# A change to a kernel

A Trainium2 kernel in raw Bass. Each change is traced through the code before it is run; then its result is given, and at the end why.

## The inputs

From the reference program:

~~~python
D_MODEL = 1024
BATCH = 1
SEQ = 128
DEPTH = 1
DEC_BATCH = 1
DEC_SEQ = 1024
PAST_LEN = 128
F32 = jnp.float32
GRID_W = 64
EPS = 1e-6
NEG = -1e30
M_HEADS = 4
M_WIDTH = D_MODEL // 2
M_DH = M_WIDTH // M_HEADS
M_CHUNK = 64
A_HEADS = 8
A_KV = 2
A_REP = A_HEADS // A_KV
A_DH = (D_MODEL // 2) // A_HEADS
WINDOW = 128
BLOCK = 128
ROPE_BASE = 10000.0
IN_SIZES = (M_WIDTH, M_WIDTH, M_WIDTH, M_WIDTH, 4 * M_HEADS, A_HEADS * A_DH, A_KV * A_DH, A_KV * A_DH)
IN_COLS = 4 * M_WIDTH + 4 * M_HEADS + (A_HEADS + 2 * A_KV) * A_DH
N_KEYS = 128
N_EXPERTS = N_KEYS * N_KEYS
P_HEADS = 8
P_DKEY = 256
P_HALF = P_DKEY // 2
P_TOPK = 16
P_TOKBLK = 128
kernel_name = 'hybrid_mlstm_swa_peer_diffusion_step'
_drawn_inputs = setup_inputs
def setup_inputs(seed: int = 0) -> dict:
    key = jax.random.key(seed)
    ks = jax.random.split(key, 28)
    def nrm(k, shape, s=1.0):
        return (s * jax.random.normal(k, shape)).astype(F32)
    gate_base = jnp.tile(jnp.repeat(jnp.array([0.0, 3.0], F32), M_HEADS), 2)
    return {
        'x_prompt': nrm(ks[0], (BATCH, SEQ, D_MODEL)),
        'x_sample': nrm(ks[1], (DEC_BATCH, DEC_SEQ, D_MODEL)),
        'c': nrm(ks[2], (DEC_BATCH, D_MODEL)),
        'cache_attn_k': nrm(ks[3], (DEC_BATCH, DEPTH, PAST_LEN, A_KV, A_DH)),
        'cache_attn_v': nrm(ks[4], (DEC_BATCH, DEPTH, PAST_LEN, A_KV, A_DH)),
        'state_mlstm_C': nrm(ks[5], (DEC_BATCH, DEPTH, 2, M_HEADS, M_DH, M_DH)),
        'state_mlstm_n': nrm(ks[6], (DEC_BATCH, DEPTH, 2, M_HEADS, M_DH)),
        'state_mlstm_m': nrm(ks[7], (DEC_BATCH, DEPTH, 2, M_HEADS)),
        'c_ctx': nrm(ks[8], (D_MODEL,)),
        'w_ada': nrm(ks[9], (DEPTH, D_MODEL, 6 * D_MODEL), D_MODEL ** -0.5),
        'b_ada': nrm(ks[10], (DEPTH, 6 * D_MODEL), 0.01),
        'norm1_g': 1.0 + nrm(ks[11], (DEPTH, D_MODEL), 0.05),
        'norm2_g': 1.0 + nrm(ks[12], (DEPTH, D_MODEL), 0.05),
        'w_in': nrm(ks[13], (DEPTH, D_MODEL, IN_COLS), D_MODEL ** -0.5),
        'b_gates': gate_base + nrm(ks[14], (DEPTH, 4 * M_HEADS), 0.5),
        'mh_norm_g': 1.0 + nrm(ks[15], (DEPTH, M_WIDTH), 0.05),
        'q_norm_g': 1.0 + nrm(ks[16], (DEPTH, A_DH), 0.05),
        'k_norm_g': 1.0 + nrm(ks[17], (DEPTH, A_DH), 0.05),
        'sink_logits': nrm(ks[18], (DEPTH, A_HEADS)),
        'w_out': nrm(ks[19], (DEPTH, D_MODEL, D_MODEL), D_MODEL ** -0.5),
        'peer_w_q': nrm(ks[20], (DEPTH, D_MODEL, P_HEADS * P_DKEY), D_MODEL ** -0.5),
        'peer_sub_a': nrm(ks[21], (DEPTH, N_KEYS, P_HALF), P_HALF ** -0.5),
        'peer_sub_b': nrm(ks[22], (DEPTH, N_KEYS, P_HALF), P_HALF ** -0.5),
        'peer_u': nrm(ks[23], (DEPTH, N_EXPERTS, D_MODEL), D_MODEL ** -0.5),
        'peer_v': nrm(ks[24], (DEPTH, N_EXPERTS, D_MODEL), P_HEADS ** -0.5),
    }
def setup_inputs(seed=0):
    import zlib
    import numpy as np
    out = dict(_drawn_inputs(seed))
    spreads = {}
    factors = {'state_mlstm_C': 5.638,
     'state_mlstm_n': 8.0,
     'state_mlstm_m': 8.0,
     'mh_norm_g': 3.198,
     'q_norm_g': 7.988,
     'sink_logits': 44.354}
    for name, (base, spread) in spreads.items():
        noise = np.random.default_rng([zlib.crc32(name.encode()), seed]).standard_normal(out[name].shape)
        drawn = base * np.exp(spread * noise) if base else spread * noise
        out[name] = __import__('jax').numpy.asarray(drawn.astype(out[name].dtype))
    for name, factor in factors.items():
        out[name] = (out[name] * factor).astype(out[name].dtype)
    return out
~~~

## The kernel

This version passes the check below. Parts that the changes do not touch are left out, as marked.

~~~python
from contextlib import ExitStack
from itertools import chain, repeat
import numpy as np
import concourse.bass as bass
from concourse import mybir
ALU = mybir.AluOpType
ACT = mybir.ActivationFunctionType
AX = mybir.AxisListType
F32 = mybir.dt.float32
U32 = mybir.dt.uint32
P = 128
D = 1024
KD = D // P
TILES = 9
COND = 2
MH, MW = 4, 512
AH, AKV, ADH = 8, 2, 64
QKH = AH + AKV
PH, TOPK = 8, 16
SLOTS = PH * TOPK
GROUP = 8
NSIDE = 2 * PH
# ... lines 23 to 31 left out
class Count:
    def __init__(self, eng, sem, per=0, t=0, tick=None):
        self.eng, self.sem, self.base, self.k, self.tick = eng, sem, t * per, 0, tick
    def link(self, ins):
        self.k += 1
        ins.then_inc(self.sem, 1)
        self.eng.wait_ge(self.sem, self.base + self.k)
        if self.tick is not None:
            self.eng.sem_inc(self.tick, 1)
def conditioning(nc, g, io):
# ... lines 42 to 44 left out
    with ExitStack() as ctx:
        def sb(name, shape, dt=F32):
            return ctx.enter_context(nc.sbuf_tensor(name, shape, dt))
        def sem(name):
            return ctx.enter_context(nc.semaphore(name))
# ... lines 50 to 57 left out
        ss = sb("ada_ss", [P, TILES])
# ... lines 59 to 78 left out
        with nc.Block() as block:
            @block.sync
            def _(sp):
# ... lines 82 to 93 left out
            def _(act):
# ... lines 95 to 97 left out
                act.activation(silu[:], cond[:], ACT.Exp, scale=-1.0).then_inc(s_exp, 1)
                for i in range(TILES):
                    act.wait_ge(s_x[i % 2], 16 * (i // 2 + 1))
                    act.activation(sq[:], xt[:, i % 2, :], ACT.Square, accum_out=ss[:, i:i + 1]).then_inc(s_sq, 1)
# ... lines 102 to 107 left out
            def _(pool):
# ... lines 109 to 125 left out
            def _(pe):
# ... lines 127 to 154 left out
            def _(dve):
# ... lines 156 to 160 left out
                dve.tensor_tensor(silu[:], silu[:], cond[:], ALU.mult).then_inc(s_silu, 1)
                for j in range(RING):
                    dve.sem_inc(s_free[j], 1)
                with dve.Fori(0, NCH // RING) as r:
                    for j in range(RING):
                        dve.wait_ge(s_mm, r * RING + (j + 1))
                        o = r * (RING * CH) + j * CH
                        dve.tensor_tensor(mod[:, bass.ds(o, CH)], acc[j][0:COND, :], mod[:, bass.ds(o, CH)],
                                          ALU.add).then_inc(s_free[j], 1)
                dve.wait_ge(s_sq, TILES)
                dve.tensor_scalar(g.rstd[:], ss[:], 1.0 / D, EPS, ALU.mult, ALU.add).then_inc(s_ms, 1)
# ... lines 172 to 187 left out
def project_in(nc, g, io):
    with ExitStack() as ctx:
        def sb(name, shape, dt=F32):
            return ctx.enter_context(nc.sbuf_tensor(name, shape, dt))
        def sem(name):
            return ctx.enter_context(nc.semaphore(name))
        def psum(name):
            return ctx.enter_context(nc.psum_tensor(name, [P, 512], F32))
# ... lines 196 to 198 left out
        heads = sb("in_heads", [P, QKH * ADH + AKV * ADH + 4 * MH])
# ... lines 200 to 205 left out
        gates = sb("in_gates", [P, P])
# ... lines 207 to 224 left out
        s_mid = sem("in_dve_chain")
# ... lines 226 to 241 left out
        with nc.Block() as block:
            @block.sync
            def _(sp):
# ... lines 245 to 257 left out
            def _(pool):
                pool.memset(gates[:], 0.0).then_inc(s_small, 1)
                def tile(t):
                    pool.wait_ge(s_x, t * 16 + 16)
                    pool.tensor_tensor(xn[:], xn[:], g.rstd[:, bass.ds(t, 1)].to_broadcast([P, D]),
                                       ALU.mult).then_inc(s_xn, 1)
                    pool.wait_ge(s_normed, t + 1)
                    pool.sem_inc(g.s_tick, 1)
                    src = heads[:, 0:QKH * ADH].rearrange("p (h s c) -> p h s c", s=2, c=ADH // 4)
                    dst = turned[:].rearrange("p (h s c) -> p h s c", s=2, c=ADH // 4)
                    pool.tensor_copy(dst[:, :, 0, :], src[:, :, 1, :])
                    pool.tensor_copy(dst[:, :, 1, :], src[:, :, 0, :]).then_inc(s_swap, 1)
# ... lines 270 to 273 left out
            def _(pe):
                pe.wait_ge(g.s_w_in, 16 * KD)
                def tile(t, first=False):
# ... lines 277 to 312 left out
                    pe.transpose(akTp[:, 2 * P:3 * P], gates[:], g.ident[:]).then_inc(s_attT, 1)
# ... lines 314 to 317 left out
            def _(act):
                def tile(t, cnd, first=False):
                    act.wait_ge(s_xT, t + 1)
                    if not first:
                        act.wait_ge(s_z, t * 6)
                    for k in range(4, KD):
                        last = act.activation(hT[:, k, :], xTp[1][:, (k - 4) * P:(k - 3) * P], ACT.Identity,
                                              bias=g.shift[:, 0, k, cnd:cnd + 1], scale=g.scale[:, 0, k, cnd:cnd + 1])
                    last.then_inc(s_hT1, 1)
                    act.wait_ge(s_rt_in, t + 1)
                    act.activation(rms[:], rms[:], ACT.Sqrt).then_inc(s_rt, 1)
                    act.wait_ge(s_z, t * 6 + 3)
                    if not first:
                        act.wait_ge(s_qkT, t * 2)
                        act.wait_ge(s_kv_out, t * 16)
                    act.activation(q[:], zp[2][:], ACT.Copy, scale=float(P) ** -0.5).then_inc(s_za, 1)
                    act.wait_ge(s_z, t * 6 + 4)
                    act.activation(kv[:, 0:MW], zp[0][:], ACT.Copy).then_inc(s_za, 1)
                    act.wait_ge(s_z, t * 6 + 5)
                    act.activation(kv[:, MW:2 * MW], zp[1][:], ACT.Copy).then_inc(s_za, 1)
                    act.wait_ge(s_z, t * 6 + 6)
                    act.activation(g.mo[:, t, :], zp[2][:], ACT.Copy).then_inc(s_za, 1)
                    act.wait_ge(s_za, t * 4 + 3)
                    act.dma_start(g.kv_dram[t], kv[:]).then_inc(s_kv_out, 16)
                    if not first:
                        act.wait_ge(s_qkT_out, t * 16)
                        act.wait_ge(s_aqT_out, t * 16)
                    for i in range(2):
                        act.wait_ge(s_qkT, t * 2 + (i + 1))
                        act.activation(qkT[:, i * MW:(i + 1) * MW], xTp[i][:], ACT.Copy).then_inc(s_qkTe, 1)
                    act.wait_ge(s_qkTe, t * 2 + 2)
                    act.dma_start(g.qkT_dram[t], qkT[:]).then_inc(s_qkT_out, 16)
                    act.wait_ge(s_attT, t + 1)
                    act.activation(aqT[:], aqTp[:], ACT.Copy).then_inc(s_aqTe, 1)
                    act.wait_ge(s_aqTe, t + 1)
                    act.dma_start(g.aqT_dram[t], aqT[:]).then_inc(s_aqT_out, 16)
# ... lines 354 to 360 left out
            def _(dve):
# ... lines 362 to 365 left out
                def tile(t, cnd, first=False):
# ... lines 367 to 379 left out
                    dve.tensor_copy(heads[:, 0:NQ], zp[0][:]).then_inc(s_zd, 1)
                    dve.wait_ge(s_z, t * 6 + 2)
                    dve.tensor_copy(heads[:, NQ:NQ + REST], zp[1][:, 0:REST]).then_inc(s_zd, 1)
# ... lines 383 to 386 left out
                    dve.tensor_scalar(rms[:], rms[:], 1.0 / ADH, EPS, ALU.mult, ALU.add).then_inc(s_rt_in, 1)
# ... lines 388 to 390 left out
                    dve.tensor_tensor(heads[:, 0:NK], heads[:, 0:NK], g10[:], ALU.mult).then_inc(s_normed, 1)
                    dve.wait_ge(s_normed, t + 1)
                    if first:
                        dve.tensor_copy(g.new_kv[:], heads[:, NQ:NQ + 2 * AKV * ADH]).then_inc(g.s_new_kv, 1)
# ... lines 395 to 409 left out
                    dve.tensor_tensor(gv, heads[:, NK + AKV * ADH:].rearrange("p (a r) -> p a r", a=4),
                                      bg[:].rearrange("p (a r) -> p a r", a=4), ALU.add).then_inc(s_att, 1)
# ... lines 412 to 419 left out
def mlstm(nc, g, io):
    ROW = TILES * P
    with ExitStack() as ctx:
        def sb(name, shape, dt=F32):
            return ctx.enter_context(nc.sbuf_tensor(name, shape, dt))
        def sem(name):
            return ctx.enter_context(nc.semaphore(name))
        def psum(name, shape):
            return ctx.enter_context(nc.psum_tensor(name, shape, F32))
# ... lines 429 to 476 left out
        s_mid = sem("ml_dve_chain")
# ... lines 478 to 480 left out
        with nc.Block() as block:
# ... lines 482 to 484 left out
            def _(sp):
# ... lines 486 to 488 left out
                def load(t, first=False):
                    for d in range(2):
                        ti = tiles(t)[d]
                        if not first:
                            sp.wait_ge(s_o, t * 4 - 2 + 2 * d)
                            sp.wait_ge(s_gk, t * 2 - 1 + d)
                            sp.sem_inc(g.s_tick, 1)
# ... lines 496 to 510 left out
            def _(act):
                for d in range(2):
                    act.wait_ge(s_dve, 2 + d)
                    act.activation(cum[d][:], cum[d][:], ACT.Exp, scale=-1.0).then_inc(s_exp, 1)
                    act.wait_ge(s_exp, d + 1)
                    act.activation(cum[d][:], cum[d][:], ACT.Ln, bias=1.0).then_inc(s_ln, 1)
                def step(t, first=False):
                    for d in range(2):
# ... lines 519 to 525 left out
                        act.activation(cols[d][:, 4, :], misc[:, P:P + MH], ACT.Exp).then_inc(s_cols, 1)
# ... lines 527 to 542 left out
            def _(pool):
# ... lines 544 to 548 left out
                def step(t, first=False):
                    for d in range(2):
                        u = t * 2 + d
                        if not first:
                            pool.wait_ge(s_col, u - 1)
                            pool.sem_inc(g.s_tick, 1)
                        pool.tensor_copy(rfix[d][:], rows[d][:, bass.ds(tiles(t)[d] * P, P)]).then_inc(s_r, 1)
                    for d in range(2):
# ... lines 557 to 561 left out
                        pool.tensor_tensor(gk[d][:], kk[d][:], cols[d][:, 3, :].unsqueeze(2).to_broadcast([P, MH, P]),
                                           ALU.mult).then_inc(s_gk, 1)
# ... lines 564 to 567 left out
            def _(pe):
# ... lines 569 to 626 left out
            def _(dve):
# ... lines 628 to 638 left out
                for d in range(2):
# ... lines 640 to 666 left out
                    dve.tensor_tensor(chunks(rows[d][96:96 + MH, :]), chunks(rows[d][0:MH, :]), last_negM,
                                      ALU.add).then_inc(s_rows, 1)
                def step(t, state, first=False):
                    for d in range(2):
# ... lines 671 to 677 left out
                        dve.tensor_tensor(sT[d][:], qkP[:], ew[d][:], ALU.mult).then_inc(s_s, 1)
                        for p in range(2):
                            dve.wait_ge(s_c, u * 2 + (p + 1))
                            dve.wait_ge(s_cols, u + 1)
                            for j in range(2):
                                h = 2 * p + j
                                dve.scalar_tensor_tensor(state[d][:, h, :], state[d][:, h, :], cols[d][:, 4, h:h + 1],
                                                         cP[:, j, 0:C1], ALU.mult, ALU.add).then_inc(s_cn, 1)
# ... lines 686 to 688 left out
                            dve.tensor_tensor(nv, nv, oP[p][:, :, 0:C1], ALU.add).then_inc(s_n, 1)
# ... lines 690 to 693 left out
                        dve.tensor_tensor(g.h_dir[d][:, ti, :].rearrange("p (h n) -> p h n", h=MH), num[d][:, :, 0:P],
                                          den[d][:].unsqueeze(2).to_broadcast([P, MH, P]), ALU.mult).then_inc(s_h, 1)
# ... lines 696 to 698 left out
def attend(nc, g, io):
    with ExitStack() as ctx:
        def sb(name, shape, dt=F32):
            return ctx.enter_context(nc.sbuf_tensor(name, shape, dt))
        def sem(name):
            return ctx.enter_context(nc.semaphore(name))
        def psum(name):
            return ctx.enter_context(nc.psum_tensor(name, [P, 512], F32))
# ... lines 707 to 730 left out
        ss = sb("at_ss", [P, 1])
# ... lines 732 to 780 left out
        def interleave(t, front, tail):
            work = iter(()) if isinstance(t, int) and t == 0 else tail
# ... lines 783 to 792 left out
        with nc.Block() as block:
            @block.sync
            def _(sp):
# ... lines 796 to 816 left out
            def _(pool):
                pool.wait_ge(s_small, 64)
                def tile(t, first=False):
                    c = Count(pool, s_pool, POOLS, t)
                    if not first:
                        pool.wait_ge(s_mixm, t)
                        pool.wait_ge(s_sc, t * AH)
                    pool.tensor_copy(kw[:], g.akT[:, :, bass.ds(t * P, 3 * P)]).then_inc(s_kw, 1)
                    c.link(pool.tensor_tensor(hs[:], g.h_dir[0][:, t, :], g.h_dir[1][:, t, :], ALU.add))
                    pool.tensor_tensor(hq[:], hs[:], hs[:], ALU.mult).then_inc(s_hs, 1)
                    pool.wait_ge(s_hr, t + 1)
                    hv = hs[:].rearrange("p (h n) -> p h n", h=MH)
                    c.link(pool.tensor_tensor(hv, hv, hr[:].unsqueeze(2).to_broadcast([P, MH, P]), ALU.mult))
                    c.link(pool.tensor_tensor(hs[:], hs[:], mhg[:], ALU.mult))
                    if not first:
                        pool.wait_ge(s_mT, t)
                    pool.tensor_tensor(mix[:, 0:MW], hs[:], sg[:], ALU.mult).then_inc(s_mixm, 1)
# ... lines 834 to 837 left out
            def _(pe):
                def front(t, work):
# ... lines 840 to 849 left out
                    def turn(h):
                        pe.wait_ge(s_p, t * AH + (h + 1))
                        if not (first and h < 2):
                            pe.wait_ge(s_pT, t * AH + (h - 1))
                        for j in range(4):
                            mm = pe.transpose(tP[h % 2][:, j * P:(j + 1) * P], p[h % 2][:, j * P:(j + 1) * P], g.ident[:])
                        mm.then_inc(s_pTp, 1)
# ... lines 857 to 869 left out
                    for h in range(AH):
# ... lines 871 to 875 left out
                        if h in (0, 1, 2, 6):
                            next(work, None)
                    values(AH - 1)
                def tail(t, cnd):
                    first = isinstance(t, int) and t == 0
# ... lines 881 to 885 left out
                    for k in range(KD):
# ... lines 887 to 889 left out
                    if first:
                        pe.wait_ge(s_wo, 16 * KD)
                    pe.wait_ge(s_mTa, t + 1)
                    pe.wait_ge(s_mTd, t + 1)
                    for half in range(2):
                        for k in range(KD):
                            mm = pe.matmul(uP[2 - 2 * half][:], mixT[:, k, :], w_out[:, k, half * 512:(half + 1) * 512],
                                           start=(k == 0), stop=(k == KD - 1))
# ... lines 898 to 900 left out
                    for k in range(KD):
# ... lines 902 to 906 left out
                    for k in range(KD):
# ... lines 908 to 912 left out
            def _(act):
                def front(t, work):
                    first = isinstance(t, int) and t == 0
                    if not first:
                        act.wait_ge(s_mixm, t)
                    act.activation(sg[:], g.mo[:, t, :], ACT.Exp, scale=-1.0).then_inc(s_sge, 1)
                    def weigh(h):
# ... lines 920 to 922 left out
                        act.activation(p[h % 2][:], s[h % 2][:], ACT.Exp, bias=nmx[:, h:h + 1],
                                       accum_out=rs[:, h:h + 1]).then_inc(s_p, 1)
                    weigh(0)
                    for h in range(AH):
# ... lines 927 to 932 left out
                        if h in (0, 4, 5):
                            next(work, None)
# ... lines 935 to 938 left out
                    act.activation(es[:], es[:], ACT.Exp).then_inc(s_es, 1)
                def tail(t, cnd):
                    first = isinstance(t, int) and t == 0
# ... lines 942 to 947 left out
                    act.activation(xn[:], x1[:], ACT.Square, accum_out=ss[:]).then_inc(s_sq, 1)
                    yield
                    act.wait_ge(s_ms, t + 1)
                    act.activation(ss[:], ss[:], ACT.Sqrt).then_inc(s_rt, 1)
                    yield
                    act.wait_ge(s_xT, t + 1)
                    for k in range(4, KD):
                        last = act.activation(h2T[:, k, :], uP[2][:, (k - 4) * P:(k - 3) * P], ACT.Identity,
                                              bias=g.shift[:, 1, k, cnd:cnd + 1], scale=g.scale[:, 1, k, cnd:cnd + 1])
# ... lines 957 to 968 left out
            def _(dve):
                def front(t, work):
                    first = isinstance(t, int) and t == 0
                    c = Count(dve, s_front, FRONT, t)
                    dve.wait_ge(s_hs, t + 1)
                    c.link(dve.tensor_reduce(hr[:], hq[:].rearrange("p (h n) -> p h n", h=MH), AX.X, ALU.add))
                    dve.tensor_scalar(hr[:], hr[:], 1.0 / P, EPS, ALU.mult, ALU.add).then_inc(s_hm, 1)
                    dve.wait_ge(s_q, t * 32 + 32)
                    for h in range(AH):
# ... lines 978 to 980 left out
                        dve.sem_inc(g.s_tick, 1)
                        dve.tensor_tensor_reduce(out=s[h % 2][:], in0=sP[h % 2][:], in1=mask[:], scale=float(ADH) ** -0.5,
                                                 scalar=sink[:, h:h + 1], op0=ALU.add, op1=ALU.max,
                                                 accum_out=mxs[:, h:h + 1]).then_inc(s_s, 1)
                        dve.wait_ge(s_s, t * AH + (h + 1))
                        dve.tensor_scalar(nmx[:, h:h + 1], mxs[:, h:h + 1], -1.0, None, ALU.mult).then_inc(s_nm, 1)
                        if h == 1:
                            dve.wait_ge(s_sge, t + 1)
                            c.link(dve.tensor_scalar(sg[:], sg[:], 1.0, None, ALU.add))
                            c.link(dve.reciprocal(sg[:], sg[:]))
                        if h in (0, 3, 5, 6):
                            next(work, None)
# ... lines 993 to 995 left out
                    dve.tensor_tensor(es[:], sink[:], nmx[:], ALU.add).then_inc(s_dif, 1)
                    dve.wait_ge(s_hrt, t + 1)
                    dve.reciprocal(hr[:], hr[:]).then_inc(s_hr, 1)
                    next(work, None)
                    dve.wait_ge(s_es, t + 1)
                    dve.wait_ge(s_p, t * AH + AH)
                    c.link(dve.tensor_tensor(es[:], es[:], rs[:], ALU.add))
                    c.link(dve.reciprocal(es[:], es[:]))
# ... lines 1004 to 1006 left out
                    dve.tensor_tensor(mix[:, MW:D].rearrange("p (h n) -> p h n", h=AH),
                                      aP[:].rearrange("p (h n) -> p h n", h=AH),
                                      es[:].unsqueeze(2).to_broadcast([P, AH, ADH]), ALU.mult).then_inc(s_mixa, 1)
                def tail(t, cnd):
                    first = isinstance(t, int) and t == 0
                    c = Count(dve, s_tail, TAIL, t)
# ... lines 1013 to 1018 left out
                    for half in range(2):
                        hc = slice(half * 512, (half + 1) * 512)
                        dve.wait_ge(s_wo_mm, t * 2 + (half + 1))
                        c.link(dve.tensor_tensor(x1[:, hc], uP[2 - 2 * half][:], g.gate1[:, cnd, hc], ALU.mult))
                        dve.tensor_tensor(x1[:, hc], x1[:, hc], x[:, hc], ALU.add).then_inc(s_x1, 1)
                    yield
                    dve.wait_ge(s_sq, t + 1)
                    dve.tensor_scalar(ss[:], ss[:], 1.0 / D, EPS, ALU.mult, ALU.add).then_inc(s_ms, 1)
                    yield
                    dve.wait_ge(s_rt, t + 1)
                    c.link(dve.reciprocal(ss[:], ss[:]))
                    dve.tensor_scalar(xn[:], x1[:], ss[:], None, ALU.mult).then_inc(s_xn, 1)
# ... lines 1031 to 1034 left out
                    for k in range(4):
                        last = dve.tensor_scalar(h2T[:, k, :], uP[1][:, k * P:(k + 1) * P], g.scale[:, 1, k, cnd:cnd + 1],
                                                 g.shift[:, 1, k, cnd:cnd + 1], ALU.mult, ALU.add)
# ... lines 1038 to 1043 left out
def peer(nc, g, io):
    PAIR = 2 * GROUP
    TURNS = SLOTS // PAIR
    NG = NSIDE // 4
    LINKS = NG * 4 + 1 + 2 * 4 + 13
    BATCH = 2
    NB = PAIR // BATCH
    LOW = -3.0e38
    with ExitStack() as ctx:
        def sb(name, shape, dt=F32):
            return ctx.enter_context(nc.sbuf_tensor(name, shape, dt))
        def sem(name):
            return ctx.enter_context(nc.semaphore(name))
        w_q = sb("pe_w_q", [P, KD, 2 * D])
        subT = sb("pe_subT", [P, 2, P])
        h2T = sb("pe_h2T", [P, KD, P])
# ... lines 1060 to 1062 left out
        val = sb("pe_val", [P, NSIDE, TOPK])
        idx = sb("pe_idx", [P, NSIDE, TOPK], U32)
        idf = sb("pe_idf", [P, NSIDE, TOPK])
        cand = sb("pe_cand", [P, PH, TOPK * TOPK])
        crest = rest[:].rearrange("p (h s) k -> p h (s k)", s=2)
        top = sb("pe_top", [P, PH, TOPK])
        pos = sb("pe_pos", [P, PH, TOPK], U32)
        psel = sb("pe_pos_part", [P, 2, SLOTS], U32)
        pself = sb("pe_pos_partf", [P, 2, SLOTS])
        iota = sb("pe_iota", [P, TOPK])
        ab = sb("pe_ab", [P, 2, SLOTS])
        gsum = sb("pe_gsum", [P, PH])
        gex = sb("pe_gexp", [P, PH, TOPK])
# ... lines 1076 to 1082 left out
        dot = sb("pe_dot", [P, PAIR])
        gelu = sb("pe_gelu", [P, PAIR])
        w = sb("pe_w", [P, PAIR])
        diag = sb("pe_diag", [P, GROUP, P])
        zero = sb("pe_zero", [P, 512])
# ... lines 1088 to 1094 stand in the diff
        s_c = sem("pe_scores_done")
# ... lines 1096 to 1101 stand in the diff
        s_g = [sem(f"pe_fetched{i}") for i in range(GROUP)]
        s_idx = sem("pe_fetch_idx_ready")
        s_h = sem("pe_h2_in")
        s_x = sem("pe_x1_in")
        s_dot = sem("pe_dot_ready")
# ... lines 1107 to 1112 left out
        s_out = sem("pe_out_ready")
        s_st = sem("pe_stored")
        with nc.Block() as block:
            @block.sync
            def _(sp):
# ... lines 1118 to 1125 stand in the diff
                    sp.wait_ge(s_dot, t * SLOTS + SLOTS)
                    sp.dma_start(h2[:], g.h2_dram[t + 1]).then_inc(s_h, 16)
                    sp.wait_ge(s_out, t + 1)
                    sp.dma_start(io.y[t], x1[:]).then_inc(s_st, 16)
                    sp.wait_ge(s_st, t * 16 + 16)
                    sp.dma_start(x1[:], g.x1_dram[t + 1]).then_inc(s_x, 16)
                sp.wait_ge(s_q, NG)
                sp.dma_start(flat, g.h2T_dram[1]).then_inc(s_hT, 16)
                with sp.Fori(0, TILES - 2) as t:
                    sp.wait_ge(s_q, t * NG + 2 * NG)
# ... lines 1136 to 1142 left out
            def _(pool):
                pool.iota(iota[:], pattern=[[1, TOPK]], base=0, channel_multiplier=0,
                          allow_small_or_imprecise_dtypes=True).then_inc(s_const, 1)
                pool.memset(zero[:], 0.0).then_inc(s_const, 1)
                def turn(t, r, first=False):
                    n = t * TURNS + r
                    for half in range(2):
                        if not first:
                            pool.wait_ge(s_dot, n * PAIR - PAIR + GROUP * (half + 1))
                            pool.sem_inc(g.s_tick, 1)
                        pool.tensor_copy(idg[half][:], g.eidx[:, t, bass.ds(r * PAIR + half * GROUP, GROUP)]).then_inc(s_idx, 1)
                        pool.wait_ge(s_idx, n * 2 + (half + 1))
                        for j in range(GROUP):
                            i = half * GROUP + j
                            if not (first and half == 0):
                                pool.wait_ge(s_pv, n * PAIR + (i - GROUP + 1))
                            pool.sem_inc(g.s_tick, 1)
                            pool.indirect_dma_start(out=ring[j][:], out_offset=None, in_=io.uv,
                                                    in_offset=bass.IndirectOffsetOnAxis(ap=idg[half][:, j:j + 1], axis=0),
# ... lines 1162 to 1171 stand in the diff
            @block.tensor
            def _(pe):
                def query(t, b, j, first=False):
                    if j == 0 and not (first and b < 2):
                        pe.wait_ge(s_qT, t * NG + (b - 1))
# ... lines 1177 to 1179 left out
                    for k in range(KD):
                        mm = pe.matmul(qP[b % 2][:, j, :], w_q[:, k, i * P:(i + 1) * P], h2T[:, k, :],
                                       start=(k == 0), stop=(k == KD - 1))
                    if j == 3:
                        mm.then_inc(s_q, 1)
                def scores(t, b, first=False):
                    pe.wait_ge(s_qT, t * NG + (b + 1))
                    if not (first and b < 2):
                        pe.wait_ge(s_sc, t * NG + (b - 1))
# ... lines 1189 to 1191 left out
                def turn(t, r, retrieve=False):
                    n = t * TURNS + r
                    for i in range(PAIR):
                        pe.wait_ge(s_diag, n * PAIR + (i + 1))
                        for b in range(2):
                            mm = pe.matmul(acc[b][:], diag[:, i % GROUP, :], ring[i % GROUP][:, D + b * 512:D + (b + 1) * 512],
                                           start=False, stop=False)
                        mm.then_inc(s_pv, 1)
                        m = r * NB + i // BATCH if retrieve else 0
                        if retrieve and i % BATCH == 1:
                            if m < NSIDE:
                                query(t + 1, m // 4, m % 4)
                            if m >= 7 and (m - 7) % 4 == 0 and (m - 7) // 4 < NG:
                                scores(t + 1, (m - 7) // 4)
                def tile(t, first=False, more=True):
                    if not first:
                        pe.wait_ge(s_gated, t * 2)
                    for b in range(2):
                        pe.matmul(acc[b][:], zero[:, 0:P], zero[:], start=True, stop=False)
                    if more:
                        for r in range(3):
                            turn(t, r, True)
                    with pe.Fori(3 if more else 0, TURNS) as r:
                        turn(t, r)
                    for b in range(2):
                        mm = pe.matmul(acc[b][:], zero[:, 0:P], zero[:], start=False, stop=True)
# ... lines 1218 to 1225 stand in the diff
                        scores(0, b - 1, True)
                scores(0, NG - 1, True)
                tile(0, True)
                with pe.Fori(1, TILES - 1) as t:
                    tile(t)
                tile(TILES - 1, more=False)
            @block.scalar
            def _(act):
                def turned(t, b, first=False):
                    act.wait_ge(s_q, t * NG + (b + 1))
                    if not (first and b < 2):
                        act.wait_ge(s_c, t * NG + (b - 1))
                    act.activation(qT[b % 2][:], qP[b % 2][:], ACT.Copy).then_inc(s_qT, 1)
                def out(t, b, first=False):
                    act.wait_ge(s_c, t * NG + (b + 1))
# ... lines 1241 to 1249 stand in the diff
                        sl = slice(q * BATCH, (q + 1) * BATCH)
                        act.wait_ge(s_dot, n * PAIR + BATCH * (q + 1))
                        act.activation(gelu[:, sl], dot[:, sl], ACT.Gelu_apprx_tanh).then_inc(s_gelu, 1)
                        act.wait_ge(s_w, n * NB + (q + 1))
                        for i in range(q * BATCH, (q + 1) * BATCH):
                            if not (first and i < GROUP):
                                act.wait_ge(s_pv, n * PAIR + (i - GROUP + 1))
                            act.activation(diag[:, i % GROUP, :], g.ident[:], ACT.Copy, scale=w[:, i:i + 1]).then_inc(s_diag, 1)
                        m = r * NB + q if retrieve else 0
                        if retrieve:
                            if m >= 6 and (m - 6) % 4 == 0 and (m - 6) // 4 < NG:
# ... lines 1261 to 1274 stand in the diff
                            turn(t, r)
                for b in range(NG):
                    turned(0, b, True)
# ... lines 1278 to 1284 stand in the diff
                tile(TILES - 1, more=False)
            @block.vector
            def _(dve):
                def top16(c, rows, src, left, v, ix, last_sem=None):
# ... lines 1289 to 1303 left out
                    for r in rows[2:]:
                        ins = dve.max_index(ix[:, r, 0:8], v[:, r, 0:8], src[:, r, :])
                        if last_sem is not None and r == end:
                            ins.then_inc(last_sem, 1)
                    for r in rows[:-1]:
# ... lines 1309 to 1355 stand in the diff
                    for q in range(NB):
                        sl = slice(q * BATCH, (q + 1) * BATCH)
                        for i in range(q * BATCH, (q + 1) * BATCH):
                            j = i % GROUP
                            dve.wait_ge(s_g[j], n * 32 + 16 * (i // GROUP + 1))
                            dve.tensor_tensor_reduce(out=ring[j][:, 0:D], in0=ring[j][:, 0:D], in1=h2[:],
                                                     scale=1.0, scalar=0.0, op0=ALU.mult, op1=ALU.add,
                                                     accum_out=dot[:, i:i + 1]).then_inc(s_dot, 1)
                        next(work, None)
# ... lines 1365 to 1379 stand in the diff
                    dve.wait_ge(s_acc, t + 1)
                    dve.wait_ge(s_x, t * 16 + 16)
                    for b in range(2):
                        hc = slice(b * 512, (b + 1) * 512)
                        dve.tensor_tensor(gated[:, hc], acc[b][:], g.gate2[:, cnd, hc], ALU.mult).then_inc(s_gated, 1)
# ... lines 1385 to 1394 stand in the diff
def program(nc, tensors):
    ctx = ExitStack()
    io = Names()
    io.x = tensors["x"]
    io.cond_cols = tensors["cond_cols"]
    io.w_ada = tensors["w_ada"]
    io.b_ada = tensors["b_ada"]
    io.norm_cols = tensors["norm_cols"]
    io.w_in = tensors["w_in"]
    io.b_gates = tensors["b_gates"]
    io.head_norm = tensors["head_norm"]
    io.trig = tensors["trig"]
    io.m0 = tensors["m0"]
    io.c0 = tensors["c0"]
    io.cache_kT = tensors["cache_kT"]
    io.cache_v = tensors["cache_v"]
    io.att_mask = tensors["att_mask"]
    io.sink = tensors["sink"]
    io.mh_g = tensors["mh_g"]
    io.w_out = tensors["w_out"]
    io.w_q = tensors["w_q"]
    io.subT = tensors["subT"]
    io.uv = tensors["uv"]
    io.y = tensors["y"]
    io.new_kv = tensors["new_kv"]
    io.new_c = tensors["new_c"]
    io.new_m = tensors["new_m"]
    with ctx:
        def sb(name, shape, dt=F32):
            return ctx.enter_context(nc.sbuf_tensor(name, shape, dt))
# ... lines 1425 to 1430 left out
        g.shift = sb("shift", [P, 2, KD, COND])
        g.scale = sb("scale", [P, 2, KD, COND])
        g.gate2 = sb("gate2", [P, COND, D])
        g.new_kv = sb("new_kv", [P, 2 * AKV * ADH])
        g.eidx = sb("eidx", [P, TILES, SLOTS], U32)
        g.gates = sb("gates", [P, TILES, SLOTS])
        g.s_w_in = ctx.enter_context(nc.semaphore("w_in_in"))
        g.s_tick = ctx.enter_context(nc.semaphore("tick"))
# ... lines 1439 to 1445 left out
        with ExitStack() as mixers:
            def msb(name, shape, dt=F32):
                return mixers.enter_context(nc.sbuf_tensor(name, shape, dt))
# ... lines 1449 to 1451 left out
            with ExitStack() as weights:
                g.w_in = weights.enter_context(nc.sbuf_tensor("w_in", [P, KD, IN_COLS], F32, side="right"))
# ... lines 1454 to 1463 left out
def layout(inputs):
# ... lines 1465 to 1467 left out
    def cols(a):
        return a.reshape(a.shape[0], KD, P).transpose(2, 0, 1)
# ... lines 1470 to 1475 left out
    for pos in (tok // GRID_W, tok % GRID_W):
        ang = pos.astype(np.float32)[:, None] * inv[None, :]
# ... lines 1478 to 1495 left out
    return {
        "x": np.concatenate([A["x_prompt"][0], A["x_sample"][0]]).reshape(TILES, P, D),
        "cond_cols": np.stack([A["c_ctx"], A["c"][0]]).reshape(COND, KD, P).transpose(2, 1, 0),
# ... lines 1499 to 1513 left out
        "w_q": A["peer_w_q"][0],
# ... lines 1515 to 1542 left out
~~~

## The check

Each version is built for the chip and then run in the instruction-level simulator with its race detector on. The run must end, and the outputs must be finite and agree with the reference within bounds. A version can fail by a data race, a semaphore race, a deadlock, NaN or inf, wrong values, a read of memory that it has not written, or a refusal by the build. The simulator fills memory that was never written with NaN and refuses most reads of bytes that still belong to an earlier tile.

## Change 1, to the kernel above

~~~diff
--- before.py
+++ after.py
@@ -1088,7 +1088,7 @@
         acc = [ctx.enter_context(nc.psum_tensor(f"pe_acc{i}", [P, 512], F32)) for i in range(2)]
         s_small = sem("pe_small_in")
         s_const = sem("pe_const_ready")
-        s_wq = sem("pe_w_q_in")
+        s_wq = [sem(f"pe_w_q_in{b}") for b in range(NG)]
         s_hT = sem("pe_h2T_in")
         s_q = sem("pe_q_done")
         s_qT = sem("pe_qT_ready")
@@ -1096,6 +1096,7 @@
         s_sc = sem("pe_scores_ready")
         s_top = sem("pe_sides_done")
         s_mid = sem("pe_dve_chain")
+        s_mid0 = sem("pe_dve_chain_tile0")
         s_gd = sem("pe_gate_diff")
         s_ge = sem("pe_gate_exp")
         s_route = sem("pe_route_done")
@@ -1118,8 +1119,9 @@
                 flat = h2T[:].rearrange("p k n -> p (k n)")
                 sp.dma_start(subT[:], io.subT).then_inc(s_small, 16)
                 sp.dma_start(flat, g.h2T_dram[0]).then_inc(s_hT, 16)
-                for k in range(KD):
-                    sp.dma_start(w_q[:, k, :], io.w_q[k * P:(k + 1) * P, :]).then_inc(s_wq, 16)
+                for b in range(NG):
+                    cb = slice(b * 4 * P, (b + 1) * 4 * P)
+                    sp.dma_start(w_q[:, :, cb], io.w_q[:, cb].rearrange("(k p) n -> p k n", p=P)).then_inc(s_wq[b], 16)
                 sp.dma_start(h2[:], g.h2_dram[0]).then_inc(s_h, 16)
                 sp.dma_start(x1[:], g.x1_dram[0]).then_inc(s_x, 16)
                 def after(t, more=True):
@@ -1162,10 +1164,13 @@
                                                     ).then_inc(s_g[j], 16)
                 pool.wait_ge(s_route, 1)
                 turn(0, 0, True)
-                with pool.Fori(1, TURNS) as r:
+                with pool.Fori(1, TURNS // 2) as r:
+                    turn(0, r)
+                pool.wait_ge(s_route, 2)
+                with pool.Fori(TURNS // 2, TURNS) as r:
                     turn(0, r)
                 with pool.Fori(1, TILES) as t:
-                    pool.wait_ge(s_route, t + 1)
+                    pool.wait_ge(s_route, t + 2)
                     pool.sem_inc(g.s_tick, 1)
                     with pool.Fori(0, TURNS) as r:
                         turn(t, r)
@@ -1218,8 +1223,8 @@
                     mm.then_inc(s_acc, 1)
                 pe.wait_ge(s_const, 2)
                 pe.wait_ge(s_small, 16)
-                pe.wait_ge(s_wq, 16 * KD)
                 for b in range(NG):
+                    pe.wait_ge(s_wq[b], 16)
                     for j in range(4):
                         query(0, b, j, True)
                     if b >= 1:
@@ -1241,9 +1246,9 @@
                     if not first:
                         act.wait_ge(s_top, t * NG + (b + 1 - NG))
                     act.activation(sc[:, 4 * b:4 * b + 4, :], cP[b % 2][:], ACT.Copy).then_inc(s_sc, 1)
-                def gate_exp(t):
-                    act.wait_ge(s_gd, t + 1)
-                    act.activation(gex[:], gex[:], ACT.Exp).then_inc(s_ge, 1)
+                def gate_exp(n, heads=slice(0, PH)):
+                    act.wait_ge(s_gd, n)
+                    act.activation(gex[:, heads, :], gex[:, heads, :], ACT.Exp).then_inc(s_ge, 1)
                 def turn(t, r, first=False, retrieve=False):
                     n = t * TURNS + r
                     for q in range(NB):
@@ -1261,14 +1266,17 @@
                                 turned(t + 1, (m - 6) // 4)
                             if m >= 10 and (m - 10) % 4 == 0 and (m - 10) // 4 < NG:
                                 out(t + 1, (m - 10) // 4)
+                            if isinstance(t, int) and t == 0 and m == 15:
+                                gate_exp(2, slice(PH // 2, PH))
                 def tile(t, first=False, more=True):
                     if first or more:
                         for r in range(3):
                             turn(t, r, first and r == 0, more)
-                        with act.Fori(3, 5) as r:
+                        late = 6 if first else 5
+                        with act.Fori(3, late) as r:
                             turn(t, r)
-                        gate_exp(t + 1)
-                        with act.Fori(5, TURNS) as r:
+                        gate_exp(t + 3)
+                        with act.Fori(late, TURNS) as r:
                             turn(t, r)
                     else:
                         with act.Fori(0, TURNS) as r:
@@ -1278,7 +1286,7 @@
                     if b >= 1:
                         out(0, b - 1, True)
                 out(0, NG - 1, True)
-                gate_exp(0)
+                gate_exp(1, slice(0, PH // 2))
                 tile(0, True)
                 with act.Fori(1, TILES - 1) as t:
                     tile(t)
@@ -1309,47 +1317,49 @@
                         dve.max_index(ix[:, r, 8:16], v[:, r, 8:16], left[:, r, :])
                     c.link(dve.max_index(ix[:, end, 8:16], v[:, end, 8:16], left[:, end, :]))
                     yield
-                def retrieval(c, t):
-                    for b in range(NG):
+                def retrieval(c, t, n, h0=0, h1=PH):
+                    H = h1 - h0
+                    hh, ss = slice(h0, h1), slice(h0 * TOPK, h1 * TOPK)
+                    for b in range(h0 // 2, h1 // 2):
                         dve.wait_ge(s_sc, t * NG + (b + 1))
                         dve.sem_inc(g.s_tick, 1)
                         yield from top16(c, range(4 * b, 4 * b + 4), sc, rest, val, idx, s_top)
-                    v4 = val[:].rearrange("p (h s) k -> p h s k", s=2)
-                    c4 = cand[:].rearrange("p h (a b) -> p h a b", a=TOPK)
-                    c.link(dve.tensor_tensor(c4, v4[:, :, 0, :].unsqueeze(3).to_broadcast([P, PH, TOPK, TOPK]),
-                                             v4[:, :, 1, :].unsqueeze(2).to_broadcast([P, PH, TOPK, TOPK]), ALU.add))
+                    v4 = val[:].rearrange("p (h s) k -> p h s k", s=2)[:, hh]
+                    c4 = cand[:].rearrange("p h (a b) -> p h a b", a=TOPK)[:, hh]
+                    c.link(dve.tensor_tensor(c4, v4[:, :, 0, :].unsqueeze(3).to_broadcast([P, H, TOPK, TOPK]),
+                                             v4[:, :, 1, :].unsqueeze(2).to_broadcast([P, H, TOPK, TOPK]), ALU.add))
                     yield
-                    for b in range(2):
+                    for b in range(h0 // 4, h1 // 4):
                         yield from top16(c, range(4 * b, 4 * b + 4), cand, crest, top, pos)
-                    dve.tensor_tensor(gex[:], top[:], top[:, :, 0:1].to_broadcast([P, PH, TOPK]),
+                    dve.tensor_tensor(gex[:, hh, :], top[:, hh, :], top[:, hh, 0:1].to_broadcast([P, H, TOPK]),
                                       ALU.subtract).then_inc(s_gd, 1)
-                    posf = pos[:].rearrange("p h k -> p (h k)")
-                    c.link(dve.tensor_scalar(psel[:, 0, :], posf, 4, None, ALU.logical_shift_right))
-                    c.link(dve.tensor_scalar(psel[:, 1, :], posf, TOPK - 1, None, ALU.bitwise_and))
-                    c.link(dve.tensor_copy(pself[:], psel[:]))
-                    c.link(dve.tensor_copy(idf[:], idx[:]))
+                    posf = pos[:].rearrange("p h k -> p (h k)")[:, ss]
+                    c.link(dve.tensor_scalar(psel[:, 0, ss], posf, 4, None, ALU.logical_shift_right))
+                    c.link(dve.tensor_scalar(psel[:, 1, ss], posf, TOPK - 1, None, ALU.bitwise_and))
+                    c.link(dve.tensor_copy(pself[:, :, ss], psel[:, :, ss]))
+                    c.link(dve.tensor_copy(idf[:, 2 * h0:2 * h1, :], idx[:, 2 * h0:2 * h1, :]))
                     yield
-                    i4 = idf[:].rearrange("p (h s) k -> p h s k", s=2)
+                    i4 = idf[:].rearrange("p (h s) k -> p h s k", s=2)[:, hh]
                     for side, hit in enumerate((cand[:], crest)):
-                        h3 = hit.rearrange("p h (a b) -> p (h a) b", a=TOPK)
-                        h4 = hit.rearrange("p h (a b) -> p h a b", a=TOPK)
-                        c.link(dve.tensor_tensor(h3, pself[:, side, :].unsqueeze(2).to_broadcast([P, SLOTS, TOPK]),
-                                                 iota[:].unsqueeze(1).to_broadcast([P, SLOTS, TOPK]), ALU.is_equal))
+                        h3 = hit[:, hh].rearrange("p h (a b) -> p (h a) b", a=TOPK)
+                        h4 = hit[:, hh].rearrange("p h (a b) -> p h a b", a=TOPK)
+                        c.link(dve.tensor_tensor(h3, pself[:, side, ss].unsqueeze(2).to_broadcast([P, H * TOPK, TOPK]),
+                                                 iota[:].unsqueeze(1).to_broadcast([P, H * TOPK, TOPK]), ALU.is_equal))
                         yield
-                        c.link(dve.tensor_tensor(h4, h4, i4[:, :, side, :].unsqueeze(2).to_broadcast([P, PH, TOPK, TOPK]),
+                        c.link(dve.tensor_tensor(h4, h4, i4[:, :, side, :].unsqueeze(2).to_broadcast([P, H, TOPK, TOPK]),
                                                  ALU.mult))
                         yield
-                        c.link(dve.tensor_reduce(ab[:, side, :], h3, AX.X, ALU.add))
+                        c.link(dve.tensor_reduce(ab[:, side, ss], h3, AX.X, ALU.add))
                         yield
-                    c.link(dve.scalar_tensor_tensor(g.eidx[:, t, :], ab[:, 0, :], float(P), ab[:, 1, :], ALU.mult, ALU.add))
-                    dve.wait_ge(s_ge, t + 1)
-                    c.link(dve.tensor_reduce(gsum[:], gex[:], AX.X, ALU.add))
-                    c.link(dve.reciprocal(gsum[:], gsum[:]))
-                    dve.tensor_tensor(g.gates[:, t, :].rearrange("p (h k) -> p h k", h=PH), gex[:],
-                                      gsum[:].unsqueeze(2).to_broadcast([P, PH, TOPK]), ALU.mult).then_inc(s_route, 1)
-                    dve.wait_ge(s_route, t + 1)
+                    c.link(dve.scalar_tensor_tensor(g.eidx[:, t, ss], ab[:, 0, ss], float(P), ab[:, 1, ss], ALU.mult, ALU.add))
+                    dve.wait_ge(s_ge, n)
+                    c.link(dve.tensor_reduce(gsum[:, hh], gex[:, hh, :], AX.X, ALU.add))
+                    c.link(dve.reciprocal(gsum[:, hh], gsum[:, hh]))
+                    dve.tensor_tensor(g.gates[:, t, ss].rearrange("p (h k) -> p h k", h=H), gex[:, hh, :],
+                                      gsum[:, hh].unsqueeze(2).to_broadcast([P, H, TOPK]), ALU.mult).then_inc(s_route, 1)
+                    dve.wait_ge(s_route, n)
                     dve.sem_inc(g.s_tick, 1)
-                    assert c.k == LINKS, c.k
+                    assert H < PH or c.k == LINKS, c.k
                 idle = iter(())
                 def turn(t, r, work):
                     n = t * TURNS + r
@@ -1365,15 +1375,19 @@
                         dve.wait_ge(s_gelu, n * NB + (q + 1))
                         dve.tensor_tensor(w[:, sl], gelu[:, sl], g.gates[:, t, bass.ds(r * PAIR + q * BATCH, BATCH)],
                                           ALU.mult).then_inc(s_w, 1)
-                def tile(t, cnd, more=True):
+                def tile(t, cnd, more=True, rest_of_0=None):
                     dve.wait_ge(s_h, t * 16 + 16)
                     dve.sem_inc(g.s_tick, 1)
                     if more:
-                        work = retrieval(Count(dve, s_mid, LINKS, t + 1, g.s_tick), t + 1)
-                        turn(t, 0, idle)
-                        turn(t, 1, chain(repeat(None, 4), work))
-                        for r in range(2, TURNS):
+                        work = retrieval(Count(dve, s_mid, LINKS, t, g.s_tick), t + 1, t + 3)
+                        if rest_of_0 is not None:
+                            work = chain(rest_of_0, work)
+                        else:
+                            work = chain(repeat(None, NB + 4), work)
+                        for r in range(TURNS):
                             turn(t, r, work)
+                        for _ in work:
+                            pass
                     else:
                         with dve.Fori(0, TURNS) as r:
                             turn(t, r, idle)
@@ -1385,10 +1399,10 @@
                     dve.wait_ge(s_gated, t * 2 + 2)
                     dve.tensor_tensor(x1[:], x1[:], gated[:], ALU.add).then_inc(s_out, 1)
                 dve.wait_ge(s_const, 2)
-                c = Count(dve, s_mid, LINKS, 0, g.s_tick)
-                for _ in retrieval(c, 0):
+                c = Count(dve, s_mid0, tick=g.s_tick)
+                for _ in retrieval(c, 0, 1, 0, PH // 2):
                     pass
-                tile(0, 0)
+                tile(0, 0, rest_of_0=retrieval(c, 0, 2, PH // 2, PH))
                 with dve.Fori(1, TILES - 1) as t:
                     tile(t, 1)
                 tile(TILES - 1, 1, more=False)
~~~

### Trace

1. The hunks in order.
- `s_wq` becomes `NG` = 4 semaphores; `s_mid0` is added.
- SP loads `w_q` in four column blocks of 512 instead of `KD` row blocks.
- Pool's tile 0 loop is split at `TURNS // 2`, with a wait for `s_route` 2; later tiles wait for t+2.
- PE waits `s_wq[b]` inside the query loop.
- ACT: `gate_exp(n, heads)`, an extra call at m == 15 of tile 0, `late` 6 or 5, then `gate_exp(t + 3)`.
- DVE: `retrieval` takes a head range; `val`, `cand`, `gex`, `psel`, `pself`, `idf`, `ab`, `gsum`, `g.eidx` and `g.gates` are sliced.
- DVE `tile` chains the rest of tile 0's retrieval before tile 1's; tile 0's first half runs up front on `s_mid0`.

2. Constants: PAIR = 16, TURNS = 8, NB = 8, NG = 4. LINKS = 16+1+8+13 = 38, so `top16` holds four links.

3. Weight load. `io.w_q[:, cb].rearrange("(k p) n -> p k n", p=P)` is [128, 8, 512]; the target `w_q[:, :, cb]` has the same shape, with partitions in dim 0 on the SBUF side. Block b holds column groups 4b to 4b+3. The line forming `i` in `query` is left out; `sc[:, 4 * b:4 * b + 4, :]` and `query(t + 1, m // 4, m % 4)` agree with i = 4b+j. Each block has its own semaphore, with a wait for the full 16, which is the completion rule the Trainium skill gives for DMAs. Later tiles run after all four waits.

4. Counters. `s_route` and `s_gd` reach 1 and 2 in tile 0 and 3 for tile 1. DVE tile(t) uses n = t+3 for tile t+1: tile(0) gives 3, tile(7) gives 10. Pool at t = 1 waits 3, at t = 8 waits 10. ACT `gate_exp(t + 3)` agrees. `s_mid` starts at base 0 for tile 1 (`Count(dve, s_mid, LINKS, t, ...)` with t = 0), and the base in tile(7) is 7·38. One `Count` on `s_mid0` serves both halves, and the second generator runs no line until its first `next`, so k continues. The LINKS assertion holds for the full retrieval: 16+1+8+4+6+3 = 38; halves skip it.

5. How many yields does `top16` make? Lines 1289 to 1303 are left out, but the old schedule bounds the number Y. Old work began at turn 1, q = 4, index 12 of 64. With index 12 as call 1, `s_gd` comes at call 6Y+2 and the wait for `s_ge` at call 6Y+9. ACT's old exp came after turn 4, and DVE passes index 40 only when ACT has gone beyond it. So 11+6Y+2 ≤ 40 and 11+6Y+9 ≥ 40, which leaves Y = 4 only.

6. Does tile 0's second half deadlock against ACT's m == 15? Its calls start at index 0. Sides b = 2, 3 take 8 calls, the candidate sum 1, one `top16` 4; `s_gd` is incremented in call 14, index 13, turn (1,5). ACT waits for it after (1,7), index 15. DVE would block on ACT's gelu first at index 16, so the increment precedes. DVE waits `s_ge` 2 in call 21, index 20, turn (2,4); by then its `s_w` through index 19 is given, so ACT has what it needs to pass m == 15. No cycle.

7. Tile 1 during tile 0. Call 21 ends the first generator and `chain` enters retrieval(1) in the same call, so its call k is at index 19+k. `s_sc` 5 is wanted at index 20, and `out(1, 0)` runs at m = 10. Blocks 1, 2, 3 are wanted at indices 24, 28, 32; ACT supplies them at 14, 18, 22. `out(1, 2)` waits `s_top` 3 and `out(1, 3)` waits 4: the second half gives those by about indices 4 and 8. `s_gd` 3 comes in call 26, index 45; ACT's exp follows turn 5, index 47, under `late = 6`. The `s_ge` wait is in call 33, index 52. Both fall on the right sides of 48.

8. Later tiles. `chain(repeat(None, NB + 4), work)` consumes 12 empty calls, so work starts again at index 12; `s_gd` at 37 and `s_ge` at 44 surround ACT's point 40 as before.

9. Does Pool fetch unrouted indices? First-half slots are 0 to 63 (four heads of 16). Turns 0 to 3 read `r * PAIR + half * GROUP` up to 63. `pool.wait_ge(s_route, 2)` precedes turn 4, slot 64. DVE reaches `s_route` 2 at index 20, needing only fetches of turns 0 to 2. The `eidx` write is linked, so awaited on DVE, before the `s_route` increment. DVE's own `g.gates` reads from slot 64 come at turn 4, after its wait for `s_route` 2.

10. Do the halves overlap in buffers? `crest` head h is `rest` rows 2h and 2h+1. First half: sides 0 to 7, crest heads 0 to 3, rows 0 to 7. Second: rows 8 to 15. `cand`, `top`, `pos`, `gex` split at head 4, `psel`/`pself`/`ab` at column 64, `idf` at row 8. Tile 1 then overwrites them after linked readers, with `gex` readers closed by the `s_route` wait and `top`'s reader by `s_ge`. Slices feed matching shapes: `h3` is [P, 64, 16], `pself[:, side, ss]` broadcasts to the same, reduction output [P, 64]. Head stride 256 equals 16·16, so "(h a)" still merges.

11. First half against ACT: ACT copies all four `out(0, b)` then `gate_exp(1)` on heads 0 to 3; DVE waits `s_sc` 1 and 2, and later 3 and 4. Those writes are to separate rows of `sc`. The exp of `gex` heads 4 to 7 waits `s_gd` 2, whose increment is on the writer of exactly those heads. PSUM use is unchanged.

12. Early increments: can `s_route` 2 meet Pool's wait for 1? It needs fetches that Pool issues after that wait. `s_route` 3 likewise comes at index 52, needing turn 4 fetches, after the wait for 2. `s_gd` 2 comes after DVE's `s_ge` 1 wait. Four net new semaphores are added; the total cannot be formed from the printed lines.

13. Forecast: no fault found. The riskiest new access is Pool's read of `g.eidx` from slot 64 on in tile 0, closed by `pool.wait_ge(s_route, 2)`; the riskiest ordering is `gate_exp(2)` at m == 15, closed by the index counts 13, 15 and 20. The remaining doubt lies in left-out `top16` lines and the semaphore total. A pass is expected.

Verdict before the run: it passes the check (chance of passing: 85 in 100).

### Result

The version passed the check.

## Why change 1 passed

A near version deadlocked:

~~~text
DeadlockException: Deadlock detected!
simulate(): machine quiescent with 14 timeline(s) still parked — deadlock:
  Core 0: DVE waits for ACT, ACT waits for DVE.
  The program has branches, so an instruction said to be still to come may never run.
  Core 0: DVE is stuck at I-6677 (TensorReduce, kernel.py:1356): pe_gate_exp (Sem232) is 2 and must be >= 3. ACT I-5038 (Activation, kernel.py:1251) would add 1, but comes 24 instructions after I-4991, where ACT is stuck; 1 more instruction would add to it.
[cut]
~~~

From that version to this one:

~~~diff
--- before.py
+++ after.py
@@ -1273,5 +1273,5 @@
                         for r in range(3):
                             turn(t, r, first and r == 0, more)
-                        late = 7 if first else 5
+                        late = 6 if first else 5
                         with act.Fori(3, late) as r:
                             turn(t, r)
~~~

The most delicate place is where ACT runs tile 1's gate exponential during tile 0: `late = 6 if first else 5`, followed by `gate_exp(t + 3)`.

The rule comes from the code. ACT must reach the exponential only after DVE can give `s_gd` 3, and before any batch whose `s_w` lies behind DVE's wait for `s_ge` 3.

DVE calls `next(work, None)` once per batch, before that batch's `s_gelu` wait and `s_w` increment. With four yields per `top16`, tile 0's second half ends in call 21, at index 20. Tile 1's retrieval then gives `s_gd` 3 at index 45 and waits for `s_ge` 3 at index 52. ACT's exponential after turn 5 follows index 47, between the two.

The near version had `late = 7`, which puts the exponential after turn 6, index 55. DVE parks first, at index 52. Its `s_w` for that batch never comes, and ACT parks inside turn 6, likely on that `s_w`. The message agrees: DVE at a `TensorReduce`, `pe_gate_exp` "is 2 and must be >= 3", and ACT's adding instruction 24 further on.

A value of 5 would fail the other way (not run): ACT would wait for `s_gd` 3 after index 39, while DVE would block on `s_gelu` at index 40.

On a chip. No chip run of this version is shown, and a pass in the simulator leaves that open.

The trace in hindsight. Step 7 decided it: `s_gd` at index 45 and `s_ge` at index 52 lie on either side of index 48, and recounting gives the same figures.

Those figures rest on step 5, where the yields of `top16` are in left-out lines. The trace derived Y = 4 from the old schedule: 13 + 6Y ≤ 40 and 20 + 6Y ≥ 40 leave only 4. The near message fits this but does not print the indices.

The pass settles the open doubts of step 12 and the close: the four added semaphores fit, and the left-out `top16` lines cause no failure under this schedule.

To carry over. When a change lengthens work fed one piece per batch between two engines that wait on each other, recount the batch index of each signal and each wait. The partner's fixed position must lie after the signal can be given and before the wait blocks it.
